# A change to a kernel

A Trainium2 kernel in Tile for eight cores. Each change is traced through the code before it is run; then its result is given, and at the end why.

## The inputs

From the reference program:

~~~python
D_MODEL = 1024
BATCH = 1
SEQ = 1024
DEPTH = 1
CHUNK = 64
Q_BLOCK = 128
HEAD_DIM = 64
FOX_HEADS = 8
SB_HEADS = 8
FOX_WIDTH = FOX_HEADS * HEAD_DIM
SB_WIDTH = SB_HEADS * HEAD_DIM
MIX_WIDTH = FOX_WIDTH + SB_WIDTH
IN_SPLITS = (FOX_WIDTH, FOX_WIDTH, FOX_WIDTH, FOX_WIDTH, FOX_HEADS,
             SB_WIDTH, SB_WIDTH, SB_WIDTH, SB_WIDTH)
IN_WIDTH = 4 * FOX_WIDTH + FOX_HEADS + 4 * SB_WIDTH
DEEPNORM_ALPHA = (2.0 * DEPTH) ** 0.25
DEEPNORM_BETA = (8.0 * DEPTH) ** -0.25
LN_EPS = 1e-5
kernel_name = "hybrid_fox_stickbreaking_deepnorm_adaln"
_drawn_inputs = setup_float32
def setup_float32(seed: int = 0) -> dict:
    key = jax.random.key(0)
    ks = jax.random.split(key, 16)
    x = jax.random.normal(ks[0], (BATCH, SEQ, D_MODEL), jnp.float32)
    c = jax.random.normal(ks[1], (BATCH, D_MODEL), jnp.float32)
    w_ada = jax.random.normal(ks[2], (DEPTH, D_MODEL, 3 * D_MODEL), jnp.float32) * (0.5 * D_MODEL ** -0.5)
    b_ada = 0.02 * jax.random.normal(ks[3], (DEPTH, 3 * D_MODEL), jnp.float32)
    col_scale = []
    for idx, w in enumerate(IN_SPLITS):
        is_value = idx in (2, 6)
        col_scale.append(jnp.full((w,), DEEPNORM_BETA if is_value else 1.0, jnp.float32))
    col_scale = jnp.concatenate(col_scale)
    w_in = jax.random.normal(ks[4], (DEPTH, D_MODEL, IN_WIDTH), jnp.float32) * (D_MODEL ** -0.5) * col_scale
    b_f = 2.0 + 0.5 * jax.random.normal(ks[5], (DEPTH, FOX_HEADS), jnp.float32)
    w_out = jax.random.normal(ks[6], (DEPTH, MIX_WIDTH, D_MODEL), jnp.float32) * (MIX_WIDTH ** -0.5) * DEEPNORM_BETA
    ln_g = 1.0 + 0.02 * jax.random.normal(ks[7], (DEPTH, D_MODEL), jnp.float32)
    ln_b = 0.02 * jax.random.normal(ks[8], (DEPTH, D_MODEL), jnp.float32)
    return {"x": x, "c": c, "w_ada": w_ada, "b_ada": b_ada, "w_in": w_in, "b_f": b_f,
            "w_out": w_out, "ln_g": ln_g, "ln_b": ln_b}
def setup_float32(seed=0):
    import zlib
    import numpy as np
    out = dict(_drawn_inputs(seed))
    spreads = {}
    factors = {'b_ada': 8.0, 'b_f': 64.0, 'ln_g': 8.19, 'ln_b': 8.56}
    for name, (base, spread) in spreads.items():
        noise = np.random.default_rng([zlib.crc32(name.encode()), seed]).standard_normal(out[name].shape)
        drawn = base * np.exp(spread * noise) if base else spread * noise
        out[name] = __import__('jax').numpy.asarray(drawn.astype(out[name].dtype))
    for name, factor in factors.items():
        out[name] = (out[name] * factor).astype(out[name].dtype)
    return out
def setup_inputs():
    return {k: jnp.asarray(v).astype(jnp.bfloat16) for k, v in setup_float32(0).items()}
~~~

## The kernel

This version passes the check below.

~~~python
import contextlib
from concourse import mybir
import concourse.bass as bass
from concourse import dve_ops
from concourse.libnrt import PhysicalAddress, get_dma_mask_from_physical, logical_to_physical_core_id
F32 = mybir.dt.float32
BF = mybir.dt.bfloat16
AF = mybir.ActivationFunctionType
ALU = mybir.AluOpType
ALPHA = 2.0 ** 0.25
EPS = 1e-5
NEG = -1e30
GROUPS = [list(range(8))]
PIECES = [(0, 512), (512, 768), (768, 1024)]
def input_shard_spec():
    cores = ("core_a", "core_b", "hbm")
    return {"c": (None, cores), "w_ada": (None, cores, None), "x": (None, cores, None)}
def kernel(tc, ins, outs):
    nc = tc.nc
    ET = mybir.EngineType
    with contextlib.ExitStack() as es:
        sb = es.enter_context(tc.sbuf_pool(name="sb", bufs=1))
        pa = es.enter_context(tc.psum_pool(name="pa", bufs=2))
        pb = es.enter_context(tc.psum_pool(name="pb", bufs=3))
        pc = es.enter_context(tc.psum_pool(name="pc", bufs=1))
        es.enter_context(tc.manual_schedule(engines={ET.PE, ET.Activation, ET.DVE, ET.SP, ET.Pool}))
        _body(tc, nc, ins, outs[0], sb, pa, pb, pc, es)
def _body(tc, nc, ins, out, sb, pa, pb, pc, es):
    x, c, w_ada, b_ada = ins["x"], ins["c"], ins["w_ada"], ins["b_ada"]
    w_in, b_f, w_out = ins["w_in"], ins["b_f"], ins["w_out"]
    ln_g, ln_b = ins["ln_g"], ins["ln_b"]
    V, A, G, PE, SP = nc.vector, nc.scalar, nc.gpsimd, nc.tensor, nc.sync
    def T(shape, dt, name):
        return sb.tile(shape, dt, name=name)
    def PA(name, dt=F32):
        return pa.tile([128, 2, 512], dt, name=name, tag="A")
    def PB(name, dt=F32):
        return pb.tile([128, 512], dt, name=name, tag="B")
    def PC(name, dt=F32):
        return pc.tile([128, 512], dt, name=name, tag="C")
    def after(ins_, on):
        tc.add_manual_dep(ins_.ins, on.ins.name,
                          mybir.DependencyInfo(mybir.DependencyClass.Sync, mybir.DependencyReason.DATA), reason="queue order")
    def mm(out_, lhsT, rhs, start, stop=True, skip=False, **kw):
        return PE.matmul(out_, lhsT=lhsT, rhs=rhs, start=start, stop=stop, skip_group_check=skip, **kw)
    ccol = T([128, 1], BF, "ccol")
    A.dma_start(out=ccol[:], in_=c[0:1, :].rearrange("o p -> p o"))
    xm = T([128, 1024], BF, "xm")
    for i in range(2):
        SP.dma_start(out=xm[:, i * 512:(i + 1) * 512], in_=x[0, :, i * 512:(i + 1) * 512])
    wa = T([128, 3072], BF, "wa")
    A.dma_start(out=wa[:, 1024:2048], in_=w_ada[0, :, 1024:2048])
    bada = T([24, 128], BF, "bada")
    A.dma_start(out=bada[:], in_=b_ada[0].rearrange("(t p) -> t p", p=128))
    W = T([128, 8, 513], BF, "W")
    goff = {0: (0, 2056), 1: (512, 2568), 2: (1536, 3592), 3: (1024, 3080)}
    def loadw(g, eng, id_):
        return [eng.dma_start(
            out=W[:, :, g * 128 + s * 64: g * 128 + (s + 1) * 64],
            in_=w_in[0, :, bass.ds(id_ * 64 + goff[g][s], 64)].rearrange("(t p) c -> p t c", p=128)) for s in range(2)]
    pid = SP.partition_id()
    loadw(3, SP, pid)
    SP.dma_start(out=W[:, :, 512:513], in_=w_in[0, :, bass.ds(pid + 2048, 1)].rearrange("(t p) c -> p t c", p=128))
    loadw(0, SP, pid)
    pieces = []
    for i, (a0, a1) in enumerate(PIECES):
        R = (a1 - a0) // 8
        nt = 128 // R
        pieces.append(dict(i=i, a0=a0, a1=a1, w=a1 - a0, h=a0 // 512, nj=a1 // 128, R=R, nt=nt, cw=1024 // nt,
                           Y=T([128, a1 - a0], BF, f"Y{i}"), ya=T([128, 8, R], BF, f"ya{i}"),
                           gat=T([128, 8, 1024 // nt], BF, f"gat{i}")))
    allcol = T([128, 8, 8], F32, "allcol")
    allsh = T([128, 8, 8], F32, "allsh")
    xd = nc.dram_tensor("xd", [8, 128, 1024], BF)
    allgate = T([128, 8, 8], F32, "allgate")
    uT = [T([128, 8, 2, 128], BF, f"uT{h}") for h in range(4)]
    bufs = [allcol, allgate] + uT + [p["ya"] for p in pieces] + [p["gat"] for p in pieces] + [allsh, xd]
    SH, XD = len(bufs) - 2, len(bufs) - 1
    idb = T([128, 128], BF, "idb")
    G.memset(idb[:], 0.0)
    G.affine_select(idb[:], idb[:], pattern=[[-1, 128]], compare_op=ALU.not_equal, fill=1.0, base=0, channel_multiplier=1)
    mh = T([128, 1], F32, "mh")
    G.memset(mh[:], -0.5)
    cx = es.enter_context(tc.collective(replica_groups=GROUPS, shared_outs=[b_[:] for b_ in bufs], sems=len(bufs)))
    def exchange(k, src, **pat):
        n_ = cx.remote_dma_broadcast_einops(bufs[k][:] if not 2 <= k < 6 else bufs[k][:].rearrange("p r t s -> p r (t s)"),
                                            src, remote_sem=cx.sems[k], **pat)
        return lambda: cx.wait_inc(cx.sems[k], n_, acquire=[bufs[k][:]])
    wrm = T([128, 512], BF, "wrm")
    V.memset(wrm[:], 0.0)
    qa = T([128, 1024], BF, "qa")
    ka = T([128, 1024], BF, "ka")
    qf = T([128, 1024], BF, "qf")
    kf = T([128, 1024], BF, "kf")
    qs = T([128, 1024], BF, "qs")
    ks = T([128, 1024], BF, "ks")
    VV = T([128, 8, 128], BF, "VV")
    for t_ in (ks[0:64, :], qf[64:128, :], kf[64:128, :]):
        V.memset(t_, 0.0)
    def warm(n, name):
        d_ = PA(name)[:, 0, :]
        for _ in range(n):
            mm(d_, wrm[:, 0:128], wrm[:], True)
    th = T([128, 1], F32, "th")
    cs = T([128, 1], BF, "cs")
    A.activation(th[:], ccol[:], AF.Tanh, scale=0.5)
    ones64 = T([128, 64], BF, "ones64")
    G.memset(ones64[:], 1.0)
    selS = T([128, 8, 32], BF, "selS")
    G.memset(selS[:], 1.0)
    G.affine_select(selS[:], selS[:], pattern=[[1, 8], [-1, 32]], compare_op=ALU.is_gt, fill=0.0, base=0, channel_multiplier=0)
    ML = T([128, 8, 128], BF, "ML")
    NL = T([128, 8, 128], BF, "NL")
    ctri = T([128, 128], F32, "ctri")
    onesf = T([128, 128], F32, "onesf")
    idf = T([128, 128], F32, "idf")
    selN = T([128, 128], BF, "selN")
    for t_, v_ in ((ML, 0.0), (NL, 0.0)):
        G.memset(t_[:].rearrange("p a b -> p (a b)").bitcast(F32), v_)
    for t_, v_ in ((ctri, 1.0), (onesf, 1.0), (idf, 0.0)):
        G.memset(t_[:], v_)
    G.memset(selN[64:96, :], 0.0)
    G.memset(selN[96:128, :], 1.0)
    st = T([128, 2, 6], F32, "st")
    mv = T([128, 2], F32, "mv")
    for i in range(2):
        V.bn_stats(st[:, i, :], xm[:, i * 512:(i + 1) * 512])
    V.scalar_tensor_tensor(cs[:], th[:], 1.0, ccol[:], op0=ALU.add, op1=ALU.mult)
    V.bn_aggr(mv[:], st[:].rearrange("p a b -> p (a b)"))
    ve1 = T([128, 1], F32, "ve1")
    rs1 = T([128, 1], F32, "rs1")
    V.tensor_scalar(ve1[:], mv[:, 1:2], EPS, None, op0=ALU.add)
    G.tensor_tensor(rs1[:], ve1[:], mh[:], op=ALU.pow)
    pm = PC("pm")
    for j in range(8, 16):
        mm(pm[:, j:j + 1], wa[:, j * 128:(j + 1) * 128], cs[:], j == 8, skip=True)
    warm(2, "warmt")
    nmr = T([128, 1], F32, "nmr")
    xn = T([128, 1024], BF, "xn")
    xnT = [T([128, 256], BF, f"xnT{h}") for h in range(4)]
    V.scalar_tensor_tensor(nmr[:], mv[:, 0:1], -1.0, rs1[:], op0=ALU.mult, op1=ALU.mult)
    A.activation(xn[:, 512:1024], xm[:, 512:1024], AF.Identity, bias=nmr[:, 0:1], scale=rs1[:, 0:1])
    V.tensor_scalar(xn[:, 0:256], xm[:, 0:256], mv[:, 0:1], rs1[:, 0:1], op0=ALU.subtract, op1=ALU.mult)
    colS, colH, colG = (T([128, 8], F32, f"col{k}") for k in range(3))
    colop = V.tensor_scalar(colS[:], pm[:, 8:16], 0.5, None, op0=ALU.mult)
    V.tensor_scalar(xn[:, 256:512], xm[:, 256:512], mv[:, 0:1], rs1[:, 0:1], op0=ALU.subtract, op1=ALU.mult)
    rcv_col = exchange(0, colS[:], repeat="R p f -> S p R f")
    rcv_u = []
    for h in range(4):
        tp = PB(f"tp{h}", BF)
        for t in range(2):
            PE.transpose(tp[:, t * 128:(t + 1) * 128], xn[:, (h * 2 + t) * 128:(h * 2 + t + 1) * 128], idb[:])
        ev = V.tensor_copy(xnT[h][:], tp[:, 0:256])
        rcv_u.append(exchange(2 + h, xnT[h][:], repeat="R p f -> S p R f"))
        if h == 0:
            after(SP.dma_start(out=wa[:, 0:1024], in_=w_ada[0, :, 0:1024]), ev)
    tpc = PC("tpc", BF)
    PE.transpose(tpc[:, 0:24], bada[:], idb[0:24, 0:24])
    bT = T([128, 24], F32, "bT")
    V.tensor_copy(bT[:], tpc[:, 0:24])
    def xrows():
        xf = xd.rearrange("r p c -> (r p) c")
        for p in pieces:
            R, cw = p["R"], p["cw"]
            for e in range(p["nt"]):
                SP.dma_start(out=p["xr"][e * R:(e + 1) * R, :], in_=xf[bass.ds(pid * R + p["a0"], R), e * cw:(e + 1) * cw])
    rcv_col()
    for r_ in rcv_u:
        r_()
    msum = T([128, 16], F32, "msum")
    V.tensor_reduce(msum[:, 8:16], allcol[:].rearrange("p r j -> p j r"), axis=mybir.AxisListType.X, op=ALU.add)
    sc1 = T([128, 8], F32, "sc1")
    V.scalar_tensor_tensor(sc1[:], msum[:, 8:16], 1.0, bT[:, 8:16], op0=ALU.add, op1=ALU.add)
    shT = T([128, 8], BF, "shT")
    Wm = T([128, 8, 513], BF, "Wm")
    def scalew(lo, hi, ts=range(8)):
        return [V.tensor_scalar(Wm[:, t, lo:hi], W[:, t, lo:hi], sc1[:, t:t + 1], None, op0=ALU.mult) for t in ts]
    bias = T([128, 3], F32, "bias")
    def biasof(gk):
        bp = PC(f"bp{gk}")
        for t in range(8):
            mm(bp[:, 0:1], W[:, t, gk * 128:(gk + 1) * 128], shT[:, t:t + 1], t == 0, t == 7)
        V.tensor_copy(bias[:, gk:gk + 1], bp[:, 0:1])
    warm(5, "warm1")
    scalew(384, 513)
    scq = scalew(0, 128)
    for ins_ in loadw(1, SP, pid):
        after(ins_, scq[4])
    bfc = T([128, 1], BF, "bfc")
    SP.dma_start(out=bfc[:], in_=b_f[0:1, bass.ds(pid, 1)].to_broadcast([128, 1]))
    marks = {}
    wo = T([128, 8, 1024], BF, "wo")
    lng, lnb = {}, {}
    for p in pieces:
        i, R, nt, cw = p["i"], p["R"], p["nt"], p["cw"]
        p["xr"] = T([128, cw], BF, f"xr{i}")
        if R not in lng:
            lng[R] = T([128, cw], BF, f"lng{R}")
            lnb[R] = T([128, cw], BF, f"lnb{R}")
    wv = w_out[0].rearrange("(s r d) c -> s d r c", s=2, d=64)
    def late():
        after(SP.dma_start(out=wa[:, 2048:3072], in_=w_ada[0, :, 2048:3072]), marks["colH"])
        loadw(2, SP, pid)
        SP.dma_start(out=wo[0:64, :, :], in_=wv[0])
    def later():
        after(SP.dma_start(out=wo[64:128, :, :], in_=wv[1]), marks["colG"])
        for R in lng:
            nt, cw = 128 // R, 1024 * R // 128
            for e in range(nt):
                SP.dma_start(out=lng[R][e * R:(e + 1) * R, :], in_=ln_g[0:1, e * cw:(e + 1) * cw].to_broadcast([R, cw]))
                SP.dma_start(out=lnb[R][e * R:(e + 1) * R, :], in_=ln_b[0:1, e * cw:(e + 1) * cw].to_broadcast([R, cw]))
    def shift():
        V.tensor_reduce(msum[:, 0:8], allsh[:].rearrange("p r j -> p j r"), axis=mybir.AxisListType.X, op=ALU.add)
        V.tensor_tensor(shT[:], msum[:, 0:8], bT[:, 0:8], op=ALU.add)
    vb = T([128, 129], F32, "vb")
    qs8 = T([128, 1], F32, "qs8")
    def biases():
        bp = PC("bp")
        for t in range(8):
            mm(bp[:, 0:129], shT[:, t:t + 1].to_broadcast([128, 128]), W[:, t, 384:513], t == 0, skip=True)
        for t in range(8):
            mm(bp[:, 132:133], W[:, t, 0:128], shT[:, t:t + 1], False, skip=True)
        V.tensor_copy(vb[:], bp[:, 0:129])
        V.tensor_copy(bias[:, 0:1], bp[:, 132:133])
        V.tensor_scalar(qs8[:], bias[:, 0:1], 0.125, None, op0=ALU.mult)
    mF = T([128, 128], BF, "mF")
    mS = T([128, 128], BF, "mS")
    idn = T([128, 128], BF, "idn")
    hA = T([128, 128], BF, "hA")
    hB = T([128, 128], BF, "hB")
    ntri = T([128, 128], BF, "ntri")
    pairM = {R: T([128, 128], F32, f"pairM{R}") for R in lng}
    pairN = {R: T([128, 128], F32, f"pairN{R}") for R in lng}
    epc = {R: T([128, 1], F32, f"epc{R}") for R in lng}
    V.memset(qs[0:64, :], 0.0)
    for R, m_ in epc.items():
        V.memset(m_[:], EPS / (ALPHA * ALPHA) * 1024 * R / 128)
    zer = T([128, 8], F32, "zer")
    V.memset(zer[:], 0.0)
    nlx = T([128, 8], F32, "nlx")
    V.memset(nlx[:, 0:1], 0.0)
    V.memset(ML[:, :, 98:101], -1.0)
    V.memset(NL[:, :, 96:98], 1.0)
    for t_, v_ in [(idn, 0.0), (hA, 0.0), (hB, 0.0), (mF, 0.0), (mS, 0.0), (ntri, -1.0)] + [(m_, 0.0) for m_ in pairM.values()]:
        V.memset(t_[:], v_)
    ks8 = ks[0:32, :].rearrange("p (b k) -> p b k", b=8)
    G.affine_select(ks8, ks8, pattern=[[-1, 8], [0, 128]], compare_op=ALU.not_equal, fill=-1.0, base=0, channel_multiplier=1)
    G.affine_select(ctri[:], ctri[:], pattern=[[1, 128]], compare_op=ALU.is_ge, fill=0.0, base=0, channel_multiplier=-1)
    G.affine_select(idn[:], idn[:], pattern=[[-1, 128]], compare_op=ALU.not_equal, fill=-1.0, base=0, channel_multiplier=1)
    G.affine_select(selN[96:128, :], selN[96:128, :], pattern=[[0, 128]], compare_op=ALU.is_ge, fill=0.0, base=-2, channel_multiplier=1)
    G.affine_select(selN[96:128, :], selN[96:128, :], pattern=[[0, 128]], compare_op=ALU.is_ge, fill=0.0, base=4, channel_multiplier=-1)
    tpre = T([128, 1], F32, "tpre")
    A.activation(tpre[:], mh[:], AF.Softplus)
    BIG, SM, HU = 1e25, 1e-10, 1e12
    pm2 = PC("pm2")
    def shiftcol():
        for j in range(8):
            mm(pm2[:, j:j + 1], wa[:, j * 128:(j + 1) * 128], cs[:], j == 0, skip=True)
        marks["colH"] = V.tensor_scalar(colH[:], pm2[:, 0:8], 0.5, None, op0=ALU.mult)
        return exchange(SH, colH[:], repeat="R p f -> S p R f")
    def put(t_, base, cm, fill, op=ALU.not_equal, step=1):
        G.affine_select(t_, t_, pattern=[[step, 128]], compare_op=op, fill=fill, base=base, channel_multiplier=cm)
    put(hA[0:64, :], 0, -2, BIG)
    put(hA[0:64, :], -1, -2, 1.0)
    put(hB[0:64, :], 1, 2, -HU, ALU.is_ge, -1)
    put(hB[0:64, :], -1, -2, -SM)
    put(hA[64:128, :], 0, -2, 1.0)
    put(hA[64:128, :], -1, -2, BIG)
    put(hB[64:128, :], -1, -2, -HU, ALU.is_ge, 1)
    put(hB[64:128, :], -1, -2, -SM)
    vp = [PB(f"vp{b}") for b in range(3)]
    def vmm(ts):
        for sti in range(8):
            b, i = divmod(sti, 3)
            for t in ts:
                mm(vp[b][:, i * 129:(i + 1) * 129], uT[t // 2][:, sti, t % 2, :], Wm[:, t, 384:513], t == 0 and i == 0, skip=True)
    QK0 = PA("qk0")
    def qk0(ts):
        for t in ts:
            for h in range(2):
                mm(QK0[:, h, :], Wm[:, t, 0:128], uT[t // 2][:, 4 * h:4 * h + 4, t % 2, :], t == 0, t == 7)
    def scaleact(lo, hi, ts):
        for t in ts:
            A.activation(Wm[:, t, lo:hi], W[:, t, lo:hi], AF.Identity, scale=sc1[:, t:t + 1])
    negb = T([128, 1], F32, "negb")
    for tq in range(4):
        vmm(range(2 * tq, 2 * tq + 2))
        if tq == 2:
            shiftcol()()
            late()
        qk0(range(2 * tq, 2 * tq + 2))
    scalew(128, 256, range(4))
    scaleact(128, 256, range(4, 8))
    shift()
    biases()
    V.scalar_tensor_tensor(negb[:], bfc[:], -1.0, vb[:, 128:129], op0=ALU.mult, op1=ALU.subtract)
    nlf = T([128, 8], F32, "nlf")
    for b in range(3):
        n = 3 if b < 2 else 2
        v3 = vp[b][:, 0:n * 129].rearrange("p (a b) -> p a b", b=129)
        A.activation(nlf[:, b * 3:b * 3 + n], v3[:, :, 128], AF.Softplus, bias=negb[:], scale=-1.0)
    def vadd(b):
        n = 3 if b < 2 else 2
        v3 = vp[b][:, 0:n * 129].rearrange("p (a b) -> p a b", b=129)
        V.tensor_tensor(VV[:, b * 3:b * 3 + n, :], v3[:, :, 0:128],
                        vb[:, 0:128].rearrange("p (o c) -> p o c", o=1).to_broadcast([128, n, 128]), op=ALU.add)
    V.tensor_tensor_scan(nlx[:, 1:8], nlf[:, 0:7], zer[:, 0:7], 0.0, op0=ALU.add, op1=ALU.add)
    nfp = PC("nfp")[:, 0:8]
    r1 = T([128, 8], F32, "nr1")
    r2 = T([128, 8], F32, "nr2")
    vadd(0)
    vadd(1)
    vadd(2)
    k0 = PA("k0")
    kt = {0: k0[:, 0, :]}
    def kmm(h, ts):
        if h not in kt:
            kt[h] = PC("k1")[:]
        for t in ts:
            mm(kt[h], Wm[:, t, 128:256], uT[t // 2][:, 4 * h:4 * h + 4, t % 2, :], t == 0, t == 7)
    kmm(0, range(0, 4))
    mm(nfp, ctri[:], nlf[:], True, False)
    mm(nfp, onesf[:], nlx[:], False, True)
    kmm(0, range(4, 8))
    V.tensor_copy(NL[:, :, 98], nfp)
    V.tensor_tensor(r1[:], nfp, NL[:, :, 98], op=ALU.subtract)
    V.tensor_copy(NL[:, :, 99], r1[:])
    V.tensor_tensor(r2[:], r1[:], NL[:, :, 99], op=ALU.subtract)
    V.tensor_copy(NL[:, :, 100], r2[:])
    A.activation(qa[:, 512:1024], QK0[:, 1, :], AF.Identity, bias=qs8[:, 0:1], scale=0.125)
    V.tensor_scalar(qa[:, 0:512], QK0[:, 0, :], bias[:, 0:1], 0.125, op0=ALU.add, op1=ALU.mult)
    G.affine_select(mF[:], mF[:], pattern=[[1, 128]], compare_op=ALU.is_ge, fill=NEG, base=0, channel_multiplier=-1)
    G.affine_select(mS[:], mS[:], pattern=[[1, 128]], compare_op=ALU.is_gt, fill=NEG, base=0, channel_multiplier=-1)
    G.affine_select(ntri[:], ntri[:], pattern=[[-1, 128]], compare_op=ALU.is_ge, fill=0.0, base=0, channel_multiplier=1)
    G.affine_select(idf[:], idf[:], pattern=[[-1, 128]], compare_op=ALU.not_equal, fill=1.0, base=0, channel_multiplier=1)
    def nfrow(h):
        np_ = PB(f"nr{h}")
        for b in range(4):
            mm(np_[:, b * 128:(b + 1) * 128], NL[:, 4 * h + b, :], idb[:], True)
        A.copy(kf[96:101, h * 512:(h + 1) * 512], np_[96:101, :])
    nfb = T([128, 1024], F32, "nfb")
    def nfbc(h):
        nbp = PB(f"nbp{h}")
        mm(nbp[:], selN[64:128, :], kf[64:128, h * 512:(h + 1) * 512], True)
        A.copy(nfb[:, h * 512:(h + 1) * 512], nbp[:])
    ms = k0[:, 1, :]
    for gk in (1, 2):
        for t in range(8):
            mm(ms[:, gk - 1:gk], W[:, t, gk * 128:(gk + 1) * 128], shT[:, t:t + 1], gk == 1 and t == 0, skip=True)
    for j in range(8):
        mm(ms[:, 2 + j:3 + j], wa[:, (16 + j) * 128:(17 + j) * 128], cs[:], False, skip=True)
    marks["colG"] = V.tensor_scalar(colG[:], ms[:, 2:10], 0.5, None, op0=ALU.mult)
    V.tensor_copy(bias[:, 1:3], ms[:, 0:2])
    V.tensor_scalar(ka[:, 0:512], kt[0], bias[:, 1:2], None, op0=ALU.add)
    rcv_gate = exchange(1, colG[:], repeat="R p f -> S p R f")
    later()
    G.tensor_copy(qf[0:64, :], qa[0:64, :])
    G.tensor_copy(qs[64:128, :], qa[64:128, :])
    nfrow(0)
    nfrow(1)
    kmm(1, range(0, 4))
    nfbc(0)
    gsum = T([128, 8], F32, "gsum")
    gT = T([128, 8], BF, "gT")
    gall = T([128, 1024], BF, "gall")
    wg = T([128, 8, 4, 258], BF, "wg")
    wsum = T([128, 8], F32, "wsum")
    wmean = T([128, 8], F32, "wmean")
    wm2 = T([128, 2, 8], BF, "wm2")
    def gatev():
        rcv_gate()
        V.tensor_reduce(gsum[:], allgate[:].rearrange("p r j -> p j r"), axis=mybir.AxisListType.X, op=ALU.add)
        V.tensor_tensor(gsum[:], gsum[:], bT[:, 16:24], op=ALU.add)
        V.tensor_scalar(gT[:], gsum[:], 0.5 / ALPHA, None, op0=ALU.mult)
    def gateall():
        gtp = PA("gtp")
        for r in range(8):
            mm(gtp[:, r // 4, (r % 4) * 128:(r % 4 + 1) * 128], gT[:, r:r + 1].to_broadcast([128, 128]), idb[:], True)
        A.copy(gall[:], gtp[:].rearrange("p a b -> p (a b)"))
        for p in pieces:
            G.memset(p["gat"][:].rearrange("p r c -> p (r c)").bitcast(F32), 0.0)
        for R, m_ in pairM.items():
            nt = 128 // R
            for k in range(-(nt - 1), nt):
                G.affine_select(m_[:], m_[:], pattern=[[-1, 128]], compare_op=ALU.not_equal, fill=1.0 / 1024, base=k * R, channel_multiplier=1)
            G.tensor_scalar(pairN[R][:], m_[:], -1.0, None, op0=ALU.mult)
    def wgv(rs_):
        for r in rs_:
            V.custom_op(dve_ops.TENSOR_TENSOR_REDUCE, out=wg[:, r, :, 0:256], in0=wo[:, r, :].rearrange("p (e c) -> p e c", e=4),
                        in1=gall[:].rearrange("p (e c) -> p e c", e=4), s0=0.0, s1=1.0, accum_out=wsum[:, r:r + 1])
    def wgm():
        V.tensor_scalar(wmean[:], wsum[:], -1.0 / 1024, None, op0=ALU.mult)
        V.tensor_copy(wm2[:, 0, :], wmean[:])
        V.tensor_tensor(wm2[:, 1, :], wmean[:], wm2[:, 0, :], op=ALU.subtract)
        for z in range(2):
            V.tensor_copy(wg[:, :, :, 256 + z], wm2[:, z, :].rearrange("p (r o) -> p r o", o=1).to_broadcast([128, 8, 4]))
    def xsums():
        for p in pieces:
            p["xs"] = T([128, 1], F32, f"xs{p['i']}")
            xj = T([128, p["cw"]], BF, f"xj{p['i']}")
            A.activation(xj[:], p["xr"][:], AF.Identity, accum_out=p["xs"][:])
    gb = [T([128, 512], F32, f"gb{h}") for h in range(2)]
    gs = [T([128, 512], F32, f"gs{h}") for h in range(2)]
    gp = {}
    def gmm(h, ts):
        if ts[0] == 0:
            gp[h] = PC(f"gp{h}")
        for t in ts:
            mm(gp[h][:], Wm[:, t, 256:384], uT[t // 2][:, 4 * h:4 * h + 4, t % 2, :], t == 0, t == 7)
        if ts[-1] == 7:
            if h == 0:
                A.activation(gb[h][:], gp[h][:], AF.Identity, bias=bias[:, 2:3])
            else:
                V.tensor_scalar(gb[h][:], gp[h][:], bias[:, 2:3], None, op0=ALU.add)
    L = {}
    mcol = T([128, 8, 2], F32, "mcol")
    junk = [T([128, 512], BF, f"junk{i}") for i in range(2)]
    def first(*two):
        zt = PA(f"z1_{two[0][2]}_{two[0][3]}")
        act = []
        for n_, (i, kc, h, j) in enumerate(two):
            n1 = min(512, (i + 1) * 128 - kc * 512)
            q0, q1 = max(j * 128, h * 512), (h + 1) * 512
            n2 = q1 - q0
            sp = PB(f"s1_{i}_{kc}")
            zp = zt[:, n_, :]
            mm(sp[:, 0:n1], qa[0:64, i * 128:(i + 1) * 128], ka[0:64, kc * 512:kc * 512 + n1], True)
            mm(zp[:, 0:n2], ka[64:128, j * 128:(j + 1) * 128], qa[64:128, q0:q1], True)
            if kc * 512 + n1 == (i + 1) * 128:
                mm(sp[:, n1 - 128:n1], hA[0:64, :], hB[0:64, :], False, skip=True)
            if q0 == j * 128:
                mm(zp[:, 0:128], hA[64:128, :], hB[64:128, :], False, skip=True)
            s0 = -3.0e38 if kc == 0 else mcol[:, i, 0:1]
            V.custom_op(dve_ops.TENSOR_TENSOR_REDUCE_ADD_MAX, out=junk[kc][:, 0:n1], in0=sp[:, 0:n1], in1=nfb[:, kc * 512:kc * 512 + n1],
                        s0=s0, s1=1.0, accum_out=mcol[:, i, kc:kc + 1])
            act.append((h, j, n2, zp))
        for h, j, n2, zp in act:
            L[(h, j)] = T([128, n2], BF, f"L_{h}_{j}")
            A.activation(L[(h, j)][:], zp[:, 0:n2], AF.Softplus)
    def msplit(h):
        m = mcol[:, 4 * h:4 * h + 4, h]
        r1_ = T([128, 4], F32, f"r1_{h}")
        mlv = ML[:, 4 * h:4 * h + 4, :]
        V.tensor_copy(mlv[:, :, 96], m)
        V.tensor_tensor(r1_[:], m, mlv[:, :, 96], op=ALU.subtract)
        V.tensor_copy(mlv[:, :, 97], r1_[:])
    def mrow(h, eng=A.copy):
        mp = PB(f"mp{h}")
        for b in range(4):
            mm(mp[:, b * 128:(b + 1) * 128], ML[:, 4 * h + b, :], idn[:], True)
        eng(qf[96:101, h * 512:(h + 1) * 512], mp[96:101, :])
    def suffix(h, eng=A.copy):
        sp = PC(f"suf{h}") if h == 0 else PB(f"suf{h}")
        js = list(range(0 if h == 0 else 1, 4 * h + 4))
        started = set()
        for j in js:
            lo = max(j * 128 - h * 512, 0)
            for e in range(2):
                l2 = max(lo, e * 256)
                if l2 < (e + 1) * 256:
                    mm(sp[e * 64:e * 64 + 32, l2 - e * 256:256], selS[:, j, :], L[(h, j)][:, l2 - lo:(e + 1) * 256 - lo],
                       e not in started, skip=True, tile_position=(0, e * 64))
                    started.add(e)
        for e in range(2):
            eng(qs[0:8, h * 512 + e * 256:h * 512 + (e + 1) * 256], sp[e * 64:e * 64 + 8, 0:256])
    p0 = [(0, 0, 0, 3), (1, 0, 0, 2), (2, 0, 0, 1), (3, 0, 0, 0)]
    p1 = [(4, 0, 1, 0), (4, 1, 1, 7), (5, 0, 1, 1), (5, 1, 1, 6), (6, 0, 1, 2), (6, 1, 1, 5), (7, 0, 1, 3), (7, 1, 1, 4)]
    first(p0[0], p0[1])
    gatev()
    scalew(256, 384)
    kmm(1, range(4, 8))
    A.activation(ka[:, 512:1024], kt[1], AF.Identity, bias=bias[:, 1:2])
    G.tensor_copy(kf[0:64, :], ka[0:64, :])
    G.tensor_copy(ks[64:128, :], ka[64:128, :])
    exchange(XD, xm[:], repeat="R p f -> S R p f")()
    xrows()
    nfbc(1)
    first(p0[2], p0[3])
    msplit(0)
    gmm(0, range(0, 4))
    first(p1[0], p1[1])
    gateall()
    gmm(0, range(4, 8))
    first(p1[2], p1[3])
    suffix(0)
    first(p1[4], p1[5])
    mrow(0)
    gmm(1, range(0, 4))
    first(p1[6], p1[7])
    msplit(1)
    def scores(p, j):
        i, h = p["i"], p["h"]
        q0, q1 = max(j * 128, p["a0"]), p["a1"]
        n = q1 - q0
        diag = q0 == j * 128
        if j == 0:
            p["ofs"] = PB(f"ofs{i}")
            p["shared"] = p["w"] <= 256
            p["rs"] = p["ofs"][:, 256:512] if p["shared"] else PB(f"rs{i}")[:, :]
        sp = PA(f"se_{i}_{j}")
        lo = q0 - max(j * 128, h * 512)
        mm(sp[:, 0, 0:n], kf[:, j * 128:(j + 1) * 128], qf[:, q0:q1], True)
        mm(sp[:, 1, 0:n], ks[:, j * 128:(j + 1) * 128], qs[:, q0:q1], True)
        mm(sp[:, 1, 0:n], ntri[:], L[(h, j)][:, lo:lo + n], False, skip=True)
        if diag and p is pieces[-1]:
            mm(sp[:, 0, 0:128], idb[:], mF[:], False, skip=True)
            mm(sp[:, 1, 0:128], idb[:], mS[:], False, skip=True)
        Pw = T([128, 2, n], BF, f"Pw_{i}_{j}")
        A.activation(Pw[:], sp[:, :, 0:n], AF.Exp)
        if diag and p is not pieces[-1]:
            G.affine_select(Pw[:, :, 0:128], Pw[:, :, 0:128], pattern=[[-1, 2], [1, 128]], compare_op=ALU.is_ge, fill=0.0,
                            base=0, channel_multiplier=-1)
        p[j] = Pw
    def pv(p, j):
        Pw = p[j]
        lo, wd = max(j * 128, p["a0"]) - p["a0"], p["w"]
        ofs, rs = p["ofs"], p["rs"]
        for b in range(lo // 128, wd // 128):
            mm(rs[:, b:b + 1], Pw[:, 0, b * 128 - lo:(b + 1) * 128 - lo], ones64[:, 0:1], j == 0 and b == 0, skip=True)
        st_ = j == 0 and not p["shared"]
        mm(ofs[0:64, lo:wd], VV[:, j, 0:64], Pw[:, 0, :], st_, skip=True)
        mm(ofs[64:128, lo:wd], VV[:, j, 64:128], Pw[:, 1, :], st_, skip=True)
    def fin1(p):
        i, nb = p["i"], p["w"] // 128
        rc = p["rc"] = T([128, nb], F32, f"rc{i}")
        V.reciprocal(rc[:], p["rs"][:, 0:nb])
        if p is not pieces[-1]:
            hl = p["rhl"] = T([128, 2, nb], BF, f"rhl{i}")
            V.tensor_copy(hl[:, 0, :], rc[:])
            V.tensor_tensor(hl[:, 1, :], rc[:], hl[:, 0, :], op=ALU.subtract)
    def fin2(p):
        i, wd, h = p["i"], p["w"], p["h"]
        go = p["a0"] - h * 512
        gg = gs[h]
        rb = PB("rbl") if p is pieces[-1] else p["rs"]
        for b in range(wd // 128):
            ob = rb[0:64, b * 128:(b + 1) * 128]
            if p is pieces[-1]:
                mm(ob, p["rc"][:, b:b + 1].to_broadcast([128, 64]), idf[:], True)
            else:
                for z in range(2):
                    mm(ob, p["rhl"][:, z, b:b + 1].to_broadcast([128, 64]), idb[:], z == 0, z == 1)
        if p is pieces[-1]:
            V.tensor_tensor(gg[0:64, go:go + wd], p["ofs"][0:64, 0:wd], gg[0:64, go:go + wd], op=ALU.mult)
            V.tensor_tensor(p["Y"][64:128, :], p["ofs"][64:128, 0:wd], gg[64:128, go:go + wd], op=ALU.mult)
            p["last"] = V.tensor_tensor(p["Y"][0:64, :], rb[0:64, 0:wd], gg[0:64, go:go + wd], op=ALU.mult)
        else:
            V.tensor_tensor(gg[0:64, go:go + wd], rb[0:64, 0:wd], gg[0:64, go:go + wd], op=ALU.mult)
            V.tensor_tensor(p["Y"][:], p["ofs"][:, 0:wd], gg[:, go:go + wd], op=ALU.mult)
        exchange(6 + i, p["Y"][:].rearrange("p (s f) -> p s f", s=8), rearrange="R P S F -> S P R F")()
    def outproj(p, mid=None):
        i, R, nt, cw = p["i"], p["R"], p["nt"], p["cw"]
        op = p["op"] = PB(f"op{i}") if p is pieces[-1] else PC(f"op{i}")
        vt = p["vt"] = PB(f"vt{i}") if p is pieces[0] else PA(f"vt{i}")[:, 0, :]
        wide = cw == 512
        mn = p["mn"] = vt[:, 1:3] if wide else op[:, 256:258]
        mm(vt[:, 0:1], pairM[R][:], epc[R][:], True, skip=True)
        mm(op[:, 0:cw], idb[:], p["xr"][:], True, skip=True)
        mm(mn[:, 0:1], pairN[R][:], p["xs"][:], False, skip=True)
        for r in range(8):
            if r == 4 and mid is not None:
                mid()
            for e in range(nt):
                rows, kw = slice(e * R, (e + 1) * R), dict(skip=True, tile_position=(0, e * R))
                if wide:
                    mm(op[rows, 0:512], p["ya"][:, r, :], wg[:, r, 2 * e:2 * e + 2, 0:256], False, **kw)
                else:
                    mm(op[rows, 0:258], p["ya"][:, r, :], wg[:, r, e, :], False, **kw)
        if wide:
            for r in range(8):
                for e in range(nt):
                    mm(mn[e * R:(e + 1) * R, :], p["ya"][:, r, :], wg[:, r, 0, 256:258], False, skip=True, tile_position=(0, e * R))
    def ln2a(p):
        i, cw, op = p["i"], p["cw"], p["op"]
        nm = p["nm"] = T([128, 1], F32, f"nm{i}")
        V.reduce_sum(nm[:], p["mn"], axis=mybir.AxisListType.X)
        sq = T([128, cw], F32, f"sq{i}")
        s2 = p["s2"] = T([128, 1], F32, f"sxx{i}")
        A.activation(sq[:], op[:, 0:cw], AF.Square, bias=nm[:, 0:1], accum_out=s2[:])
    def ln2v(p):
        mm(p["vt"][:, 0:1], pairM[p["R"]][:], p["s2"][:], False, skip=True)
    def ln2b(p):
        i, R, cw, op, vt, nm = p["i"], p["R"], p["cw"], p["op"], p["vt"], p["nm"]
        rs2 = T([128, 1], F32, f"rs2{i}")
        va = T([128, 1], F32, f"va{i}")
        if p is pieces[0]:
            V.tensor_copy(va[:], vt[:, 0:1])
            G.tensor_tensor(rs2[:], va[:], mh[:], op=ALU.pow)
        else:
            V.reciprocal(va[:], vt[:, 0:1])
            A.activation(rs2[:], va[:], AF.Sqrt)
        t1 = T([128, cw], F32, f"t1{i}")
        V.scalar_tensor_tensor(t1[:], op[:, 0:cw], nm[:, 0:1], lng[R][:], op0=ALU.add, op1=ALU.mult)
        if p is pieces[1]:
            ln2a(pieces[2])
        res = T([128, cw], BF, f"res{i}")
        V.scalar_tensor_tensor(res[:], t1[:], rs2[:, 0:1], lnb[R][:], op0=ALU.mult, op1=ALU.add)
        gather(p, res)
    def store(p, dep=None):
        R, nt = p["R"], p["nt"]
        ov = out[0, p["a0"]:p["a1"], :].rearrange("(r w) (e c) -> e w r c", r=8, e=nt)
        for e in range(nt):
            eng = A if p is pieces[-1] and e % 2 else SP
            d_ = eng.dma_start(out=ov[e], in_=p["gat"][e * R:(e + 1) * R, :, :])
            if dep is not None:
                after(d_, dep)
    def gather(p, res):
        k = 6 + len(pieces) + p["i"]
        for arm in tc.SwitchCoreId([mybir.EngineType.Pool], n=128):
            rank = arm.logical % 8
            phys = [logical_to_physical_core_id(arm.logical - rank + r, arm.node_id_4, trn_type="TRN2") for r in range(8)]
            cx.remote_dma(bufs[k][:, rank, :], res[:], remote_sem=cx.sems[k], pid=PhysicalAddress.from_phys(phys[0]).pnc,
                          routing_id=arm.pa.rid, dma_engine_mask=get_dma_mask_from_physical(arm.pa.phys, phys[0]))
            if rank == 0:
                cx.wait_inc(cx.sems[k], sum(bin(get_dma_mask_from_physical(q, phys[0])).count("1") for q in phys), acquire=[bufs[k][:]])
    def tanhs(h):
        tg = T([128, 512], F32, f"tg{h}")
        A.activation(tg[:], gb[h][:], AF.Tanh, scale=0.5)
        V.scalar_tensor_tensor(gs[h][:], tg[:], 1.0, gb[h][:], op0=ALU.add, op1=ALU.mult)
    units = [(p, j) for p in pieces for j in range(p["nj"])]
    todo = {}
    def at(idx, f, *a_):
        todo.setdefault(idx, []).append((f, a_))
    at(0, wgv, range(0, 2))
    at(1, mrow, 1, V.tensor_copy)
    at(1, suffix, 1, V.tensor_copy)
    at(1, wgv, range(2, 3))
    at(1, gmm, 1, range(4, 8))
    at(2, tanhs, 0)
    at(3, wgv, range(3, 4))
    at(4, tanhs, 1)
    at(5, wgv, range(4, 5))
    at(6, xsums)
    for k in range(3):
        at(8 + k, wgv, range(5 + k, 6 + k))
    at(10, wgm)
    idx = 0
    while idx < len(units) + 2 or any(k >= idx for k in todo):
        if idx < len(units):
            scores(*units[idx])
        if idx % 2 == 1:
            for u in (idx - 3, idx - 2):
                if 0 <= u < len(units):
                    p, j = units[u]
                    pv(p, j)
                    if j == p["nj"] - 1:
                        fin1(p)
                        tail = p is pieces[-1]
                        at(idx if tail else idx + 2, fin2, p)
                        if tail:
                            pA, pB, pC = pieces
                            sqw = T([128, 1], F32, "sqw")
                            A.activation(sqw[:], mh[:], AF.Sqrt, scale=-1.0)
                            at(idx, lambda: store(pA, pC["last"]))
                            at(idx, outproj, pB)
                            at(idx, ln2a, pB)
                            at(idx, outproj, pC, lambda: ln2v(pB))
                            at(idx, ln2b, pB)
                            at(idx, lambda: store(pB, pC["last"]))
                            at(idx, ln2v, pC)
                            at(idx, ln2b, pC)
                            at(idx, store, pC)
                        elif p is pieces[0]:
                            at(idx + 7, outproj, p)
                            at(idx + 8, ln2a, p)
                            at(idx + 9, ln2v, p)
                            at(idx + 9, ln2b, p)
        for f, a_ in todo.pop(idx, []):
            f(*a_)
        idx += 1
~~~

## The check

Each version is built for the chip and then run in the instruction-level simulator with its race detector on. The run must end, and the outputs must be finite and agree with the reference within bounds. A version can fail by a data race, a semaphore race, a deadlock, NaN or inf, wrong values, a read of memory that it has not written, or a refusal by the build. The simulator fills memory that was never written with NaN and refuses most reads of bytes that still belong to an earlier tile. Tile gives a tile its slot at its first write; tiles of one tag take their slots in the order in which the code first writes them, while other ready work may be reordered; a deadlock over slots is found when the kernel is built.

## Change 1, to the kernel above

~~~diff
--- before.py
+++ after.py
@@ -74,7 +74,8 @@
     xd = nc.dram_tensor("xd", [8, 128, 1024], BF)
     allgate = T([128, 8, 8], F32, "allgate")
     uT = [T([128, 8, 2, 128], BF, f"uT{h}") for h in range(4)]
-    bufs = [allcol, allgate] + uT + [p["ya"] for p in pieces] + [p["gat"] for p in pieces] + [allsh, xd]
+    gat2 = T([128, 8, 256], BF, "gatx")
+    bufs = [allcol, allgate] + uT + [p["ya"] for p in pieces] + [p["gat"] for p in pieces] + [gat2, allsh, xd]
     SH, XD = len(bufs) - 2, len(bufs) - 1
     idb = T([128, 128], BF, "idb")
     G.memset(idb[:], 0.0)
@@ -305,9 +306,6 @@
         V.tensor_tensor(VV[:, b * 3:b * 3 + n, :], v3[:, :, 0:128],
                         vb[:, 0:128].rearrange("p (o c) -> p o c", o=1).to_broadcast([128, n, 128]), op=ALU.add)
     V.tensor_tensor_scan(nlx[:, 1:8], nlf[:, 0:7], zer[:, 0:7], 0.0, op0=ALU.add, op1=ALU.add)
-    nfp = PC("nfp")[:, 0:8]
-    r1 = T([128, 8], F32, "nr1")
-    r2 = T([128, 8], F32, "nr2")
     vadd(0)
     vadd(1)
     vadd(2)
@@ -318,17 +316,6 @@
             kt[h] = PC("k1")[:]
         for t in ts:
             mm(kt[h], Wm[:, t, 128:256], uT[t // 2][:, 4 * h:4 * h + 4, t % 2, :], t == 0, t == 7)
-    kmm(0, range(0, 4))
-    mm(nfp, ctri[:], nlf[:], True, False)
-    mm(nfp, onesf[:], nlx[:], False, True)
-    kmm(0, range(4, 8))
-    V.tensor_copy(NL[:, :, 98], nfp)
-    V.tensor_tensor(r1[:], nfp, NL[:, :, 98], op=ALU.subtract)
-    V.tensor_copy(NL[:, :, 99], r1[:])
-    V.tensor_tensor(r2[:], r1[:], NL[:, :, 99], op=ALU.subtract)
-    V.tensor_copy(NL[:, :, 100], r2[:])
-    A.activation(qa[:, 512:1024], QK0[:, 1, :], AF.Identity, bias=qs8[:, 0:1], scale=0.125)
-    V.tensor_scalar(qa[:, 0:512], QK0[:, 0, :], bias[:, 0:1], 0.125, op0=ALU.add, op1=ALU.mult)
     G.affine_select(mF[:], mF[:], pattern=[[1, 128]], compare_op=ALU.is_ge, fill=NEG, base=0, channel_multiplier=-1)
     G.affine_select(mS[:], mS[:], pattern=[[1, 128]], compare_op=ALU.is_gt, fill=NEG, base=0, channel_multiplier=-1)
     G.affine_select(ntri[:], ntri[:], pattern=[[-1, 128]], compare_op=ALU.is_ge, fill=0.0, base=0, channel_multiplier=1)
@@ -343,6 +330,9 @@
         nbp = PB(f"nbp{h}")
         mm(nbp[:], selN[64:128, :], kf[64:128, h * 512:(h + 1) * 512], True)
         A.copy(nfb[:, h * 512:(h + 1) * 512], nbp[:])
+    kmm(0, range(8))
+    A.activation(qa[:, 512:1024], QK0[:, 1, :], AF.Identity, bias=qs8[:, 0:1], scale=0.125)
+    V.tensor_scalar(qa[:, 0:512], QK0[:, 0, :], bias[:, 0:1], 0.125, op0=ALU.add, op1=ALU.mult)
     ms = k0[:, 1, :]
     for gk in (1, 2):
         for t in range(8):
@@ -356,10 +346,20 @@
     later()
     G.tensor_copy(qf[0:64, :], qa[0:64, :])
     G.tensor_copy(qs[64:128, :], qa[64:128, :])
+    nfp = PB("nfp")[:, 0:8]
+    mm(nfp, ctri[:], nlf[:], True, False)
+    mm(nfp, onesf[:], nlx[:], False, True)
+    r1 = T([128, 8], F32, "nr1")
+    r2 = T([128, 8], F32, "nr2")
+    V.tensor_copy(NL[:, :, 98], nfp)
+    V.tensor_tensor(r1[:], nfp, NL[:, :, 98], op=ALU.subtract)
+    V.tensor_copy(NL[:, :, 99], r1[:])
+    V.tensor_tensor(r2[:], r1[:], NL[:, :, 99], op=ALU.subtract)
+    V.tensor_copy(NL[:, :, 100], r2[:])
+    kmm(1, range(0, 4))
     nfrow(0)
     nfrow(1)
-    kmm(1, range(0, 4))
-    nfbc(0)
+    kmm(1, range(4, 8))
     gsum = T([128, 8], F32, "gsum")
     gT = T([128, 8], BF, "gT")
     gall = T([128, 1024], BF, "gall")
@@ -377,8 +377,8 @@
         for r in range(8):
             mm(gtp[:, r // 4, (r % 4) * 128:(r % 4 + 1) * 128], gT[:, r:r + 1].to_broadcast([128, 128]), idb[:], True)
         A.copy(gall[:], gtp[:].rearrange("p a b -> p (a b)"))
-        for p in pieces:
-            G.memset(p["gat"][:].rearrange("p r c -> p (r c)").bitcast(F32), 0.0)
+        for t_ in [p["gat"] for p in pieces] + [gat2]:
+            G.memset(t_[:].rearrange("p r c -> p (r c)").bitcast(F32), 0.0)
         for R, m_ in pairM.items():
             nt = 128 // R
             for k in range(-(nt - 1), nt):
@@ -467,8 +467,8 @@
     p1 = [(4, 0, 1, 0), (4, 1, 1, 7), (5, 0, 1, 1), (5, 1, 1, 6), (6, 0, 1, 2), (6, 1, 1, 5), (7, 0, 1, 3), (7, 1, 1, 4)]
     first(p0[0], p0[1])
     gatev()
+    nfbc(0)
     scalew(256, 384)
-    kmm(1, range(4, 8))
     A.activation(ka[:, 512:1024], kt[1], AF.Identity, bias=bias[:, 1:2])
     G.tensor_copy(kf[0:64, :], ka[0:64, :])
     G.tensor_copy(ks[64:128, :], ka[64:128, :])
@@ -495,7 +495,7 @@
         diag = q0 == j * 128
         if j == 0:
             p["ofs"] = PB(f"ofs{i}")
-            p["shared"] = p["w"] <= 256
+            p["shared"] = p is pieces[1]
             p["rs"] = p["ofs"][:, 256:512] if p["shared"] else PB(f"rs{i}")[:, :]
         sp = PA(f"se_{i}_{j}")
         lo = q0 - max(j * 128, h * 512)
@@ -511,12 +511,15 @@
             G.affine_select(Pw[:, :, 0:128], Pw[:, :, 0:128], pattern=[[-1, 2], [1, 128]], compare_op=ALU.is_ge, fill=0.0,
                             base=0, channel_multiplier=-1)
         p[j] = Pw
-    def pv(p, j):
+    def pv(p, j, part):
         Pw = p[j]
         lo, wd = max(j * 128, p["a0"]) - p["a0"], p["w"]
         ofs, rs = p["ofs"], p["rs"]
-        for b in range(lo // 128, wd // 128):
-            mm(rs[:, b:b + 1], Pw[:, 0, b * 128 - lo:(b + 1) * 128 - lo], ones64[:, 0:1], j == 0 and b == 0, skip=True)
+        if part == 0:
+            for b in range(lo // 128, wd // 128):
+                mm(rs[:, b:b + 1], Pw[:, 0, b * 128 - lo:(b + 1) * 128 - lo], ones64[:, 0:1], not p.get("rsopen"), skip=True)
+                p["rsopen"] = True
+            return
         st_ = j == 0 and not p["shared"]
         mm(ofs[0:64, lo:wd], VV[:, j, 0:64], Pw[:, 0, :], st_, skip=True)
         mm(ofs[64:128, lo:wd], VV[:, j, 64:128], Pw[:, 1, :], st_, skip=True)
@@ -524,26 +527,21 @@
         i, nb = p["i"], p["w"] // 128
         rc = p["rc"] = T([128, nb], F32, f"rc{i}")
         V.reciprocal(rc[:], p["rs"][:, 0:nb])
-        if p is not pieces[-1]:
-            hl = p["rhl"] = T([128, 2, nb], BF, f"rhl{i}")
-            V.tensor_copy(hl[:, 0, :], rc[:])
-            V.tensor_tensor(hl[:, 1, :], rc[:], hl[:, 0, :], op=ALU.subtract)
+        hl = p["rhl"] = T([128, 2, nb], BF, f"rhl{i}")
+        V.tensor_copy(hl[:, 0, :], rc[:])
+        V.tensor_tensor(hl[:, 1, :], rc[:], hl[:, 0, :], op=ALU.subtract)
     def fin2(p):
         i, wd, h = p["i"], p["w"], p["h"]
         go = p["a0"] - h * 512
         gg = gs[h]
-        rb = PB("rbl") if p is pieces[-1] else p["rs"]
+        rb = p["rs"]
         for b in range(wd // 128):
             ob = rb[0:64, b * 128:(b + 1) * 128]
-            if p is pieces[-1]:
-                mm(ob, p["rc"][:, b:b + 1].to_broadcast([128, 64]), idf[:], True)
-            else:
-                for z in range(2):
-                    mm(ob, p["rhl"][:, z, b:b + 1].to_broadcast([128, 64]), idb[:], z == 0, z == 1)
+            for z in range(2):
+                mm(ob, p["rhl"][:, z, b:b + 1].to_broadcast([128, 64]), idb[:], z == 0, z == 1)
         if p is pieces[-1]:
-            V.tensor_tensor(gg[0:64, go:go + wd], p["ofs"][0:64, 0:wd], gg[0:64, go:go + wd], op=ALU.mult)
-            V.tensor_tensor(p["Y"][64:128, :], p["ofs"][64:128, 0:wd], gg[64:128, go:go + wd], op=ALU.mult)
-            p["last"] = V.tensor_tensor(p["Y"][0:64, :], rb[0:64, 0:wd], gg[0:64, go:go + wd], op=ALU.mult)
+            V.tensor_tensor(p["Y"][:], p["ofs"][:, 0:wd], gg[:, go:go + wd], op=ALU.mult)
+            p["last"] = V.tensor_tensor(p["Y"][0:64, :], rb[0:64, 0:wd], p["Y"][0:64, :], op=ALU.mult)
         else:
             V.tensor_tensor(gg[0:64, go:go + wd], rb[0:64, 0:wd], gg[0:64, go:go + wd], op=ALU.mult)
             V.tensor_tensor(p["Y"][:], p["ofs"][:, 0:wd], gg[:, go:go + wd], op=ALU.mult)
@@ -551,17 +549,23 @@
     def outproj(p, mid=None):
         i, R, nt, cw = p["i"], p["R"], p["nt"], p["cw"]
         op = p["op"] = PB(f"op{i}") if p is pieces[-1] else PC(f"op{i}")
-        vt = p["vt"] = PB(f"vt{i}") if p is pieces[0] else PA(f"vt{i}")[:, 0, :]
+        pl = pieces[-1]
+        vt = p["vt"] = pl["rs"][:, 500:503] if p is pieces[0] else PA(f"vt{i}")[:, 0, 0:3]
+        fresh = p is not pieces[0] or not pl.get("rsopen")
+        if p is pieces[0]:
+            pl["rsopen"] = True
+        tiles = [(slice(e * R, (e + 1) * R), dict(skip=True, tile_position=(0, e * R))) for e in range(nt)]
         wide = cw == 512
         mn = p["mn"] = vt[:, 1:3] if wide else op[:, 256:258]
-        mm(vt[:, 0:1], pairM[R][:], epc[R][:], True, skip=True)
-        mm(op[:, 0:cw], idb[:], p["xr"][:], True, skip=True)
-        mm(mn[:, 0:1], pairN[R][:], p["xs"][:], False, skip=True)
+        for rows, kw in tiles:
+            mm(op[rows, 0:cw], idb[:, rows], p["xr"][:], True, **kw)
+        for rows, kw in tiles:
+            mm(vt[rows, 0:1], pairM[R][:, rows], epc[R][:], fresh, **kw)
+            mm(mn[rows, 0:1], pairN[R][:, rows], p["xs"][:], False, **kw)
         for r in range(8):
             if r == 4 and mid is not None:
                 mid()
-            for e in range(nt):
-                rows, kw = slice(e * R, (e + 1) * R), dict(skip=True, tile_position=(0, e * R))
+            for e, (rows, kw) in enumerate(tiles):
                 if wide:
                     mm(op[rows, 0:512], p["ya"][:, r, :], wg[:, r, 2 * e:2 * e + 2, 0:256], False, **kw)
                 else:
@@ -577,8 +581,13 @@
         sq = T([128, cw], F32, f"sq{i}")
         s2 = p["s2"] = T([128, 1], F32, f"sxx{i}")
         A.activation(sq[:], op[:, 0:cw], AF.Square, bias=nm[:, 0:1], accum_out=s2[:])
+        t1 = p["t1"] = T([128, cw], F32, f"t1{i}")
+        V.scalar_tensor_tensor(t1[:], op[:, 0:cw], nm[:, 0:1], lng[p["R"]][:], op0=ALU.add, op1=ALU.mult)
     def ln2v(p):
-        mm(p["vt"][:, 0:1], pairM[p["R"]][:], p["s2"][:], False, skip=True)
+        R = p["R"]
+        for e in range(p["nt"]):
+            rows = slice(e * R, (e + 1) * R)
+            mm(p["vt"][rows, 0:1], pairM[R][:, rows], p["s2"][:], False, skip=True, tile_position=(0, e * R))
     def ln2b(p):
         i, R, cw, op, vt, nm = p["i"], p["R"], p["cw"], p["op"], p["vt"], p["nm"]
         rs2 = T([128, 1], F32, f"rs2{i}")
@@ -589,10 +598,7 @@
         else:
             V.reciprocal(va[:], vt[:, 0:1])
             A.activation(rs2[:], va[:], AF.Sqrt)
-        t1 = T([128, cw], F32, f"t1{i}")
-        V.scalar_tensor_tensor(t1[:], op[:, 0:cw], nm[:, 0:1], lng[R][:], op0=ALU.add, op1=ALU.mult)
-        if p is pieces[1]:
-            ln2a(pieces[2])
+        t1 = p["t1"]
         res = T([128, cw], BF, f"res{i}")
         V.scalar_tensor_tensor(res[:], t1[:], rs2[:, 0:1], lnb[R][:], op0=ALU.mult, op1=ALU.add)
         gather(p, res)
@@ -600,19 +606,25 @@
         R, nt = p["R"], p["nt"]
         ov = out[0, p["a0"]:p["a1"], :].rearrange("(r w) (e c) -> e w r c", r=8, e=nt)
         for e in range(nt):
-            eng = A if p is pieces[-1] and e % 2 else SP
-            d_ = eng.dma_start(out=ov[e], in_=p["gat"][e * R:(e + 1) * R, :, :])
+            last = p is pieces[-1]
+            src = gat2 if last and e >= nt // 2 else p["gat"]
+            eng = A if last and e % 2 else SP
+            d_ = eng.dma_start(out=ov[e], in_=src[e * R:(e + 1) * R, :, :])
             if dep is not None:
                 after(d_, dep)
     def gather(p, res):
         k = 6 + len(pieces) + p["i"]
+        parts = [(k, slice(0, 64)), (k + 1, slice(64, 128))] if p is pieces[-1] else [(k, slice(0, 128))]
         for arm in tc.SwitchCoreId([mybir.EngineType.Pool], n=128):
             rank = arm.logical % 8
             phys = [logical_to_physical_core_id(arm.logical - rank + r, arm.node_id_4, trn_type="TRN2") for r in range(8)]
-            cx.remote_dma(bufs[k][:, rank, :], res[:], remote_sem=cx.sems[k], pid=PhysicalAddress.from_phys(phys[0]).pnc,
-                          routing_id=arm.pa.rid, dma_engine_mask=get_dma_mask_from_physical(arm.pa.phys, phys[0]))
+            for k_, rows in parts:
+                cx.remote_dma(bufs[k_][rows, rank, :], res[rows, :], remote_sem=cx.sems[k_], pid=PhysicalAddress.from_phys(phys[0]).pnc,
+                              routing_id=arm.pa.rid, dma_engine_mask=get_dma_mask_from_physical(arm.pa.phys, phys[0]))
             if rank == 0:
-                cx.wait_inc(cx.sems[k], sum(bin(get_dma_mask_from_physical(q, phys[0])).count("1") for q in phys), acquire=[bufs[k][:]])
+                n_ = sum(bin(get_dma_mask_from_physical(q, phys[0])).count("1") for q in phys)
+                for k_, rows in parts:
+                    cx.wait_inc(cx.sems[k_], n_, acquire=[bufs[k_][:]])
     def tanhs(h):
         tg = T([128, 512], F32, f"tg{h}")
         A.activation(tg[:], gb[h][:], AF.Tanh, scale=0.5)
@@ -622,10 +634,10 @@
     def at(idx, f, *a_):
         todo.setdefault(idx, []).append((f, a_))
     at(0, wgv, range(0, 2))
+    at(0, gmm, 1, range(4, 8))
     at(1, mrow, 1, V.tensor_copy)
     at(1, suffix, 1, V.tensor_copy)
     at(1, wgv, range(2, 3))
-    at(1, gmm, 1, range(4, 8))
     at(2, tanhs, 0)
     at(3, wgv, range(3, 4))
     at(4, tanhs, 1)
@@ -639,10 +651,13 @@
         if idx < len(units):
             scores(*units[idx])
         if idx % 2 == 1:
-            for u in (idx - 3, idx - 2):
+            us = [u for u in (idx - 3, idx - 2) if 0 <= u < len(units)]
+            for u in us:
+                pv(*units[u], 0)
+            for u in us:
                 if 0 <= u < len(units):
                     p, j = units[u]
-                    pv(p, j)
+                    pv(p, j, 1)
                     if j == p["nj"] - 1:
                         fin1(p)
                         tail = p is pieces[-1]
@@ -656,6 +671,7 @@
                             at(idx, ln2a, pB)
                             at(idx, outproj, pC, lambda: ln2v(pB))
                             at(idx, ln2b, pB)
+                            at(idx, ln2a, pC)
                             at(idx, lambda: store(pB, pC["last"]))
                             at(idx, ln2v, pC)
                             at(idx, ln2b, pC)
~~~

### Trace

1. Hunks in the diff's order.
- `gat2` [128, 8, 256] BF is added and put into `bufs` before `allsh`, `xd`.
- `nfp` leaves tag C; its two matmuls and the `NL` split leave the place before `mF`.
- `kmm(0, range(8))` and the two `qa` evictions move below the defs of `nfrow` and `nfbc`.
- After `later()` come `nfp` on tag B, the split, `kmm(1, ...)` in two halves and `nfrow(0)`, `nfrow(1)`; the call `nfbc(0)` is removed there.
- `gateall` clears `gat2` too.
- `nfbc(0)` is put after `first(p0[0], p0[1])` and `gatev()`; the late half of `kmm(1)` goes from there.
- `shared` becomes `p is pieces[1]`; `pv` gets a `part`; `fin1`/`fin2` treat all pieces alike.
- `outproj` takes `vt` of piece 0 from `pl["rs"][:, 500:503]` and tiles its matmuls; `ln2v` is tiled too.
- `t1` moves to `ln2a`; `store` and `gather` split the last piece over two buffers and semaphores.
- `gmm(1, 4..7)` moves to index 0; the main loop runs part 0, then part 1, and calls `ln2a(pC)` directly.

2. Buffer indices. `bufs` is 0 allcol, 1 allgate, 2..5 uT, 6..8 ya, 9..11 gat, 12 gat2, 13 allsh, 14 xd. `SH = len(bufs) - 2` is 13 and `XD` is 14, as needed. For the last piece `k = 6 + 3 + 2 = 11` and `k + 1 = 12`, which is `gat2`. Its `cw` is 256 (R = 32, nt = 4), matching the shape.

3. Does the `nfp` move starve a read of `NL`? `NL[:, :, 98]` to `100` are written from `nfp` before `nfrow(0)` reads `NL` on PE. Columns 96:98 and the zeros came from earlier memsets. `nlf` and `nlx` are written before the matmuls. Tag B order is vp0, vp1, vp2, nfp, nr0, nr1; the vp tiles are last read by the three `vadd`s and the Softplus calls, all earlier. No gap in this part.

4. Tag C order, one slot: `bp`, then `k1`, then `gp0`, `suf0`, `gp1`. `kt[1]` is filled by `kmm(1, range(0, 4))` and `kmm(1, range(4, 8))`, read by `A.activation(ka[:, 512:1024], kt[1], ...)`, and `gp0` is first written after that in code order. No cycle appears.

5. Is `nfb` written before its first reader? The tile is `nfb = T([128, 1024], F32, "nfb")`. Its only writer is inside `nfbc(h)`: `A.copy(nfb[:, h * 512:(h + 1) * 512], nbp[:])`. Its reader is in `first`: `in0=sp[:, 0:n1], in1=nfb[:, kc * 512:kc * 512 + n1]`. Calls in the new order are:
`first(p0[0], p0[1])`, `gatev()`, `nfbc(0)`, `scalew(256, 384)`, and later `nfbc(1)`.

6. First call by hand: `p0[0] = (0, 0, 0, 3)` gives i = 0, kc = 0, so n1 = min(512, 128) = 128 and the VectorE operand is `nfb[:, 0:128]`. `p0[1] = (1, 0, 0, 2)` gives n1 = min(512, 256) = 256, reading `nfb[:, 0:256]`. Neither range has a writer yet: `nfbc(0)` writes 0:512 only afterwards, `nfbc(1)` writes 512:1024 later still.

7. Could the schedule put the copy first? All five engines stand in `manual_schedule`, and a dependency is taken from the order in which accesses are traced. The read comes first, so the later ACT copy is a write that must follow that read, not one the read waits for. No memset touches `nfb`; the DVE and Pool memset lists name `ML`, `NL`, `ctri`, `onesf`, `idf`, `selN`, `qs` and the masks, not `nfb`. The tile has not even had the first write that would give it a slot. The value feeds `accum_out=mcol[:, 0, 0:1]` and `mcol[:, 1, 0:1]`, hence `msplit(0)` and the row maxima. `p0[2]` and `p0[3]` run after `nfbc(0)` and are served.

8. Could `vt` of piece 0 lack its bank? Piece 0 ends at unit 3, whose `pv` runs at index 5, so `outproj` is at 12. `scores` of unit 10 sets `pl["rs"]` at index 10, so the name exists. At 12 `rsopen` is unset, so `fresh` is True; the two tiles of 64 rows clear all four quadrants of that bank. At 13 part 0 for units 10 and 11 starts with `not p.get("rsopen")` False, so columns 0 and 1 overwrite where bits are clear, leaving 500:503 alone. The Trainium skill's page on PSUM states that a matmul without `first_mm` overwrites where the bit is clear. `ofs0` and `rs0` were last read by `fin2` at index 7, leaving slots for `rs2` and `ofs2`.

9. `fin2` of the last piece writes `rb` over its own `rs` columns 0:256 after `reciprocal`, and piece 0's `vt` was read at index 14, before the tail. `Y[0:64]` is multiplied in two steps, one PSUM input each, so the VectorE rule of a single PSUM tensor holds. For shared piece 1, part 0 opens the bank and the `ofs` matmuls use start False on disjoint columns.

10. `gather` sends rows 0:64 on semaphore 11 and rows 64:128 on 12, and rank 0 waits on each; `store` takes e = 2, 3 from `gat2`, rows 64:128. Both halves are awaited and `gat2` is cleared in `gateall`. `t1` reads `op` and `nm` in `ln2a`, after `nm` is produced, and `lng` was loaded in `later()`.

11. Weighing: the one fault found is the moved `nfbc(0)`, which leaves the VectorE reduction of `first(p0[0], p0[1])` reading 128 and 256 columns of `nfb` before any write. It holds on every schedule and precedes the output stages. NaN downstream would only be its consequence, since the read itself is met first. The forecast is a failure by a read of unwritten memory.

Verdict before the run: it reads memory that it has not written, or goes out of bounds (chance of passing: 3 in 100).

### Result

The version read memory that it had not written, or went out of bounds.

~~~text
concourse.bass_interp.WorkerFailure: Worker process crashed during simulation: 1 (exit code 1), 2 (exit code 1), 3 (exit code 1), 4 (exit code 1), 5 (exit code 1), 6 (exit code 1), 7 (exit code 1), 8 (exit code 1)
Worker 1 raised RuntimeError: Attempt to read data for sbuf tensor nfb_510 (id: 95) accessed memory that's uninitialized
(The other workers' errors are in this exception's `raised`, and on stderr.)
~~~

## Trying a fix

Steps 5 to 7 found it: the message's `nfb_510` is the tile `nfb`, read by `first(p0[0], p0[1])` before the moved call `nfbc(0)` writes it. A repair must put that write ahead of the first reader; swapping the call to just before it keeps the rest of the new order.

~~~diff
--- before.py
+++ after.py
@@ -466,7 +466,7 @@
     p0 = [(0, 0, 0, 3), (1, 0, 0, 2), (2, 0, 0, 1), (3, 0, 0, 0)]
     p1 = [(4, 0, 1, 0), (4, 1, 1, 7), (5, 0, 1, 1), (5, 1, 1, 6), (6, 0, 1, 2), (6, 1, 1, 5), (7, 0, 1, 3), (7, 1, 1, 4)]
+    nfbc(0)
     first(p0[0], p0[1])
     gatev()
-    nfbc(0)
     scalew(256, 384)
     A.activation(ka[:, 512:1024], kt[1], AF.Identity, bias=bias[:, 1:2])
~~~

`nfrow(0)` has filled `kf[96:101, 0:512]`, so `nfbc(0)` writes `nfb[:, 0:512]` before the reads of 128 and 256 columns; `nfbc(1)` already precedes the second half's readers. Tag B takes nr0, nr1, nbp0 and then the score tiles, all promptly read, and no space is added. The risk left is a fault hidden later: the shared bank at 500:503, the tiled float32 matmuls or the split gather, none of which the failed run reached. Chance of passing: 84 in 100.

The patched version passed the check.

The run confirms that filling `nfb[:, 0:512]` ahead of `first(p0[0], p0[1])` suffices for the check; the patched version was not run on a chip. The patch cures the fault by moving one call; it also puts the matmul of `nfbc(0)` before the score matmuls in the PE queue, though the data need only its copy before the VectorE read. It gives up the change's move of `nfbc(0)` behind the first scores. Directly after the second half of `kmm(1, ...)` would serve too. No run tested the shared bank or the split gather alone.

## Why change 1 failed

The deciding rule comes from the code and the message: the bytes of a tile that a VectorE instruction reads must be written, in code order, before that read. Before the change, `nfbc(0)` directly after `kmm(1, range(0, 4))` kept it.

A chip (not run) would add whatever bytes lie there to the scores before the maxima are taken. Those maxima shift the exponentials, so whether and how far the outputs go wrong depends on those bytes.

The trace in hindsight. Steps 5 to 7 decided the case, and they hold. Step 1 is false in "`fin1`/`fin2` treat all pieces alike": `fin2` keeps `if p is pieces[-1]:` for the `Y` products. Step 10 is false in "rank 0 waits on each": `cx.wait_inc` only declares the counts, and the later `store` reads of the acquired buffers wait. Buffer indices 11 and 12, and piece 0's `outproj` at index 12, recount correctly. The failing run settles only the `nfb` read; in the pass of the patched version the simulator had no complaint about the split gather or the shared `vt` bank.

To carry over. When a change moves a call that fills bytes of a tile, list the readers of those bytes and check that the call still precedes the first of them in code order, including readers hidden in helper functions such as `first`.
